# A change to a kernel

A Trainium2 kernel in raw Bass. Each change is traced through the code before it is run; then its result is given, and at the end why.

## The inputs

From the reference program:

~~~python
D_MODEL = 1024
BATCH = 1
SEQ = 512
DEPTH = 2
GRID_W = 64
CTX_LEN = 256
D_FF = 4 * D_MODEL
N_MOD = 6
MLA_HEADS = 8
QK_NOPE = 64
QK_ROPE = 32
QK_DIM = QK_NOPE + QK_ROPE
V_DIM = 64
MLA_WIDTH = MLA_HEADS * V_DIM
Q_LORA = 256
KV_LORA = 128
AXIS_DIM = QK_ROPE // 2
ROPE_THETA = 10000.0
Q_BLOCK = 128
SM_SCALE = 1.0 / math.sqrt(QK_DIM)
CONF_WIDTH = 256
CONF_K = 31
SC_WIDTH = 256
SC_K = 3
MIX_WIDTH = MLA_WIDTH + CONF_WIDTH + SC_WIDTH
Q_END = Q_LORA
KV_START = Q_END
KV_END = KV_START + KV_LORA
ROPE_END = KV_END + QK_ROPE
CONF_END = ROPE_END + 2 * CONF_WIDTH
IN_WIDTH = CONF_END + 3 * SC_WIDTH
EPS = 1e-6
DN_HEADS = 4
DN_DK = 128
DN_DV = 128
DN_CONV = 4
DN_CHUNK = 64
DN_WIDTH = DN_HEADS * DN_DV
POOL_WINDOWS = (2, 4, 8, 16)
POOL_GROUP = 128
POOL_WIDTH = POOL_GROUP * len(POOL_WINDOWS)
SA_HEADS = 4
SA_HEAD_DIM = 128
SA_WIDTH = SA_HEADS * SA_HEAD_DIM
IDX_HEADS = 4
IDX_DIM = 64
TOPK_MAX = 256
NORM_EPS = 1e-6
N_BRANCH = 3
BRANCH_WIDTH = 512
def setup_inputs(seed=0):
    out = dict(first_inputs(seed))
    for name, value in second_inputs(seed + 1).items():
        if name != "x":
            out[name + "_2"] = value
    return out
def setup_inputs(seed=0):
    import zlib
    import numpy as np
    out = dict(_drawn_inputs(seed))
    spreads = {}
    factors = {'g_q': 7.514,
     'conf_dw_b': 5.848,
     'conf_ln_g': 3.876,
     'conf_ln_b': 8.0,
     'norm_g_2': 3.262,
     'gate_b_2': 8.0,
     'dn_onorm_2': 8.0,
     'q_norm_2': 8.0,
     'k_norm_2': 8.0}
    for name, (base, spread) in spreads.items():
        noise = np.random.default_rng([zlib.crc32(name.encode()), seed]).standard_normal(out[name].shape)
        drawn = base * np.exp(spread * noise) if base else spread * noise
        out[name] = jnp.asarray(drawn.astype(out[name].dtype))
    for name, factor in factors.items():
        out[name] = (out[name] * factor).astype(out[name].dtype)
    return out
~~~

## The kernel

This version passes the check below. Parts that the changes do not touch are left out, as marked.

~~~python
import math
from contextlib import ExitStack
import numpy as np
import concourse.bass as bass
from concourse import mybir
L = 2
NH, QD = 8, 96
BIG = 1.0e30
SMALL = -3.0e38
MARK = -3.3e38
SM1 = 1.0 / math.sqrt(96.0)
SM2 = 128.0 ** -0.5
# ... lines 13 to 27 left out
        for key, cols in IN1[:1] if last_ctx else IN1:
# ... lines 29 to 54 left out
        for key in ("sm", "qa", "ka", "va", "za", "ub", "zb"):
# ... lines 56 to 60 left out
        for key in ("kc", "qc", "vc", "zc"):
# ... lines 62 to 130 left out
    def transpose(self, *a):
        COUNT[0] += 1
        return self.e.transpose(*a)
# ... lines 134 to 137 left out
class Engine:
    def __init__(self, eng, sem, chain, task):
        self.eng, self.sem, self.chain, self.seen, self.task = eng, sem, chain, {}, task
    def wait(self, *toks):
        for t in toks:
            if t is None:
                continue
            if isinstance(t, list):
                self.wait(*t)
                continue
            sem, value = t
            if self.seen.get(sem.name, 0) < value:
                self.seen[sem.name] = value
                self.eng.wait_ge(sem.h, value)
    def __call__(self, make, *waits):
        self.wait(*waits)
        if self.chain:
            self.wait(self.last())
        self.sem.n += 1
        make(self.eng).then_inc(self.sem.h, 1)
        self.task[0].lasts[self.sem.name] = (self.sem, self.sem.n)
        return (self.sem, self.sem.n)
    def quiet(self, make, *waits):
        self.wait(*waits)
        make(self.eng)
    def dma(self, make, sem, *waits):
        self.wait(*waits)
# ... lines 165 to 171 left out
        self.gb, self.small, self.st, self.lasts = banks, small, st, {}
class Scope:
    def __init__(self, arena, task):
        self.arena, self.task, self.held = arena, task, []
# ... lines 176 to 202 left out
def program(nc, a_wbig, a_wmod, a_x, a_ctx, a_cv, a_cols1, a_cols2, a_rows2, a_const, a_out, stop=None):
# ... lines 204 to 211 left out
    with ctx:
        names = [0]
        arena = Arena((nc.sbuf_base + 31) // 32 * 32, nc.sbuf_top // 32 * 32)
        task = [None]
# ... lines 216 to 218 left out
        def sb(shape, dt=f32, stack=None):
            names[0] += 1
            a, b, toks = arena.take(4 * int(np.prod(shape[1:])))
            (stack or whole).held.append((a, b))
            for e_ in (V, A, G, S):
                e_.wait(*toks)
            return nc.alloc_sbuf_tensor_at(f"t{names[0]}", shape, dt, offset=a)
        def sem(name):
            return Sem(ctx.enter_context(nc.semaphore(name)), name)
        V, A, G, P, S = (Engine(e, sem(n), n in ("s_v", "s_a", "s_g"), task) for e, n in ((nc.vector, "s_v"), (nc.scalar, "s_a"), (nc.gpsimd, "s_g"),
                                                        (nc.tensor, "s_p"), (nc.sync, "s_s")))
        P.eng = Px(P.eng)
        X = sb([128, 4, 1024])
        first = scope()
        XC = sb([128, 2, 1024], stack=first)
        AH, AL = sb([128, 8, 512], f32r), sb([128, 8, 512], f32r)
# ... lines 235 to 243 left out
        MODS = [sb([128, 48, 2], stack=first) for _ in range(L)]
        SA1S = [sb([128, 2, 8, 2], stack=first) for _ in range(L)]
        GPS = [sb([128, 2, 8, 2], stack=first) for _ in range(L)]
# ... lines 247 to 255 left out
        ident = con("ident")
# ... lines 257 to 262 left out
        task[0] = main
        def pair():
            sm = task[0].small
            n = next(n for n in sm if n % 2 == 0 and n + 1 in sm and not busy[n] and not busy[n + 1])
            sm.remove(n)
            sm.remove(n + 1)
            sm += [n, n + 1]
            busy[n] = busy[n + 1] = True
            return PS[:, 512 * n:512 * n + 1024], n, bfree[n] + bfree[n + 1]
        def free_pair(n, toks):
            for m in (n, n + 1):
                busy[m] = False
                bfree[m] = list(toks)
# ... lines 276 to 361 left out
        GAP = (8, 6, 4)
# ... lines 363 to 371 left out
        def gap(n):
            if task[0] is main:
                for _ in range(n):
                    next(fill["work"], None)
# ... lines 376 to 384 left out
        def gemm(key, mode, act, T, tiles, w, evac, ready):
            aH, aL = act
            nb = T // 128 if mode == "TM" else w // 128
            MARKS.append((key, COUNT[0]))
            GB, gfree = [BK[n] for n in task[0].gb], bfree
            for kh in range(tiles // 2):
                u = use(key)
                split(u)
                split(u + 1)
                if u + 2 < state["fetched"]:
                    split(u + 2)
                s, hi, lo, t1, t2 = split_of[u]
                hi3, lo3 = hi.rearrange("p (k n) -> p k n", k=2), lo.rearrange("p (k n) -> p k n", k=2)
                for k in range(2):
                    kk = 2 * kh + k
                    P.wait(t1, t2, ready[kk] if isinstance(ready, dict) else ready)
                    for b in range(nb):
                        if kk == 0:
                            P.wait(gfree[task[0].gb[b]])
                        for n, (wp, ap) in enumerate(((hi3, aH), (hi3, aL), (lo3, aH))):
                            if mode == "TM":
                                lhs, rhs = ap[:, kk, 128 * b:128 * b + 128], wp[:, k, :]
                                out = GB[b][:, 0:w]
                            else:
                                lhs, rhs = wp[:, k, 128 * b:128 * b + 128], ap[:, kk, 0:T]
                                out = GB[b][:, 0:T]
                            first, final = kk == 0 and n == 0, kk == tiles - 1 and n == 2
                            def mm(e, out=out, lhs=lhs, rhs=rhs, first=first, final=final):
                                return e.matmul(out, lhs, rhs, start=first, stop=final)
                            if n == 2 and (final or (k == 1 and b == nb - 1)):
                                tok = P(mm)
                            else:
                                P.quiet(mm)
                        if kk == tiles - 1:
                            gfree[task[0].gb[b]] = evac(b, GB[b], tok)
                        if b % 2:
                            tick()
                            if later and task[0] is main:
                                later.pop(0)()
                            yield
                w_free[s] = [tok]
            MARKS.append(("." + key, COUNT[0]))
            return tok
        def rstd(out, ss, n, inv, eps, *waits):
            t = V(lambda e: e.tensor_scalar(out, ss, inv, eps, ALU.mult, ALU.add), *waits)
            return G(lambda e: e.tensor_tensor(out, out, half[:, 0:n], ALU.pow), t)
        def sumsq(src, junk, out, *waits):
            return A(lambda e: e.activation(junk, src, ACT.Square, accum_out=out), *waits)
        t0 = G(lambda e: e.memset(half[:, :], -0.5))
        for e_ in (V, A, G, P):
            e_.wait(loaded)
        P.wait(t0)
        th = main.st[:, 0:16].rearrange("p (a b) -> p a b", a=8)
        t1 = A(lambda e: e.activation(th, SCV[:, :, :], ACT.Tanh, scale=0.5))
        t1 = V(lambda e: e.tensor_scalar(th, th, 0.5, 0.5, ALU.mult, ALU.add), t1)
        scv_ready = V(lambda e: e.tensor_tensor(SCV[:, :, :], SCV[:, :, :], th, ALU.mult), t1)
        def fence():
            toks = list(task[0].lasts.values())
            for e_ in (V, A, G, P):
                e_.wait(*toks)
        s_mod = [sem(f"s_mod{n}") for n in range(16)]
        modtok = {}
        def modulation(i, slots, lo, hi):
# ... lines 448 to 459 left out
            def turn(j, a):
                rw = rows[j % 2]
                B, bn, w0 = bank()
                P.wait(a, w0)
                used[j % 2] = P(lambda e: e.transpose(B[:, 0:2], rw[:, :], ident[0:2, 0:2]))
                t = A(lambda e: e.activation(MODS[i][:, j, :], B[:, 0:2], ACT.Identity, bias=bm[:, j:j + 1]),
# ... lines 466 to 471 left out
            for j in range(lo, hi):
                W, rw = ring[j % slots], rows[j % 2]
                B, bn, w0 = bank()
                P.wait(got[j], scv_ready, w0)
                for k in range(8):
                    def mm(e, k=k):
                        return e.matmul(B[0:2, 0:128], SCV[:, k, :], W[:, k, :], start=(k == 0), stop=(k == 7))
                    tok = P(mm) if k == 7 else P.quiet(mm)
                a = A(lambda e: e.activation(rw[:, :], B[0:2, 0:128], ACT.Copy), tok, used[j % 2])
# ... lines 481 to 489 left out
        def derived(i, j, t):
            out, m = modtok.setdefault(i, []), j // 24
            if j % 24 == 15:
                gp, sc_ = c1(("g_pre_mix", "g_pre_mlp")[m], i), MODS[i][:, 24 * m + 8:24 * m + 16, :]
                t = G(lambda e: e.tensor_scalar(SA1S[i][:, m, :, :], sc_, 1.0, None, ALU.add), t)
                out.append(G(lambda e: e.tensor_tensor(SA1S[i][:, m, :, :], SA1S[i][:, m, :, :],
                                                       gp.unsqueeze(2).to_broadcast([128, 8, 2]), ALU.mult), t))
            if j % 24 == 23:
                gq, gt = c1(("g_post_mix", "g_post_mlp")[m], i), MODS[i][:, 24 * m + 16:24 * m + 24, :]
                out.append(G(lambda e: e.tensor_tensor(GPS[i][:, m, :, :], gt,
                                                       gq.unsqueeze(2).to_broadcast([128, 8, 2]), ALU.mult), t))
        def first_modulation():
            sc = scope()
            W = [sb([128, 8, 128], stack=sc) for _ in range(16)]
            row = [sb([2, 512], stack=sc) for _ in range(2)]
# ... lines 505 to 514 left out
            for g in range(4):
                B, bn, w0 = bank()
                P.wait(scv_ready, w0)
                for j in range(4 * g, 4 * g + 4):
                    P.wait(got[j])
# ... lines 520 to 522 left out
                rw = row[g % 2]
                a = A(lambda e: e.activation(rw[:, :], B[0:2, :], ACT.Copy), tok, used[g % 2])
                free_bank(bn, a)
                B, bn, w0 = bank()
                P.wait(a, w0)
                for q in range(4):
                    used[g % 2] = P(lambda e: e.transpose(B[:, 2 * q:2 * q + 2], rw[:, 128 * q:128 * q + 128],
                                                          ident[0:2, 0:2]))
                t = V(lambda e: e.tensor_tensor(MODS[0][:, 4 * g:4 * g + 4, :],
                                                B[:, 0:8].rearrange("p (a b) -> p a b", b=2),
                                                bm[:, 4 * g:4 * g + 4].unsqueeze(2).to_broadcast([128, 4, 2]),
                                                ALU.add), used[g % 2])
                free_bank(bn, t)
                derived(0, 4 * g + 3, t)
            sc.close()
        def store_split(src, k, dst, tmp_free, *waits):
            h, l = dst
# ... lines 540 to 552 stand in the diff
            gap(GAP[2])
            xn = [sb([128, nt, 128], stack=stk) for _ in range(2)]
# ... lines 555 to 575 stand in the diff
                    e1 = A(lambda e: e.activation(f[:, :], B[:, 0:T], ACT.Identity, bias=shift(k),
                                                  scale=scale(k)), tok, tfree[k % 2])
                free_bank(bn, e1)
                ready[k] = store_split(f[:, :], k, (AH[:, k, 0:T], AL[:, k, 0:T]), None, e1, afree)
                gap(k < GAP[0])
                tfree[k % 2] = ready[k]
            return ready
        def row_of(col, stk, *waits):
            row = sb([128, 1024], stack=stk)
            Q, qn, w0 = pair()
            P.wait(w0, *waits)
            P.wait(modtok[0], modtok.get(1))
            for j in range(8):
                tok = P(lambda e: e.matmul(Q[:, 128 * j:128 * j + 128],
                                           col[:, j:j + 1].to_broadcast([128, 128]), ident, start=True, stop=True))
# ... lines 591 to 608 stand in the diff
            a = V(lambda e: e.tensor_tensor(ta, p1, co, ALU.mult), *waits)
            b = V(lambda e: e.tensor_tensor(tb, p2, si, ALU.mult))
            c = G(lambda e: e.tensor_tensor(tc, p2, co, ALU.mult), *waits)
            d = G(lambda e: e.tensor_tensor(td, p1, si, ALU.mult))
            u = V(lambda e: e.tensor_tensor(d1, ta, tb, ALU.subtract), a, b, c, d)
            return [u, V(lambda e: e.tensor_tensor(d2, tc, td, ALU.add), c, d)]
        def transposes(out, srcs, waits):
            P.wait(*waits)
            for j, (o, s_) in enumerate(zip(out, srcs)):
                f = (lambda e, o=o, s_=s_: e.transpose(o, s_, ident))
                if j < len(srcs) - 1:
                    P.quiet(f)
                else:
                    return P(f)
        def attention1(qtm, ktm, Vb, nk, nt, Z8, stk, finish, aside):
# ... lines 624 to 626 left out
            PT = [sb([128, nk * 128], stack=stk) for _ in range(2)]
            sm = task[0].st
            free_h, free_p, free_t, free_s = [[], []], [None] * 3, [None] * 2, [None] * 3
            nh = (nk + 1) // 2 * 128
            was = task[0].small
            task[0].small = list(range(8))
            kq = {}
            def load_head(h, last):
                b = h % 2
                Q, qn, w0 = pair()
                tok = transposes([Q[0:96, 128 * t:128 * t + 128] for t in range(nt)],
                                 [qtm[:, t, 96 * h:96 * h + 96] for t in range(nt)], [w0])
                eq = A(lambda e: e.activation(QT[b][:, :], Q[0:96, 0:128 * nt], ACT.Copy), tok, free_h[b])
                got, at = [eq], eq
                for k0 in range(0, nk, 4):
# ... lines 642 to 648 left out
                    got.append(at)
                if h < 2:
                    for k0 in range(0, nk, 4):
# ... lines 652 to 656 left out
                        got.append(at)
                free_pair(qn, [at, eq])
                kq[h] = got
            def logits(u):
                h, t = divmod(u, nt)
                b, n, m = h % 2, u % 3, u % 2
                Q, qn, w0 = pair()
                P.wait(w0, kq[h])
# ... lines 665 to 670 left out
                mx, nm, rs, ri = (sm[:, 32 + 4 * n + j:33 + 4 * n + j] for j in range(4))
                a = V(lambda e: e.tensor_reduce(mx, lg, AX.XY, ALU.max), tok, free_s[n])
                a = V(lambda e: e.tensor_scalar(nm, mx, -SM1, None, ALU.mult), a)
                te = A(lambda e: e.activation(PP[m][:, :].rearrange("p (a n) -> p a n", a=2), lg, ACT.Exp,
                                              bias=nm, scale=SM1, accum_out=rs), a, free_p[m])
                return Q, qn, te, rs, ri
            def turned(u, job):
                Q, qn, te, rs, ri = job
                n, m = u % 3, u % 2
                tn = V(lambda e: e.reciprocal(ri, rs), te)
# ... lines 681 to 684 left out
                ev = [A(lambda e: e.activation(PT[m][:, 0:c], Q[:, 0:c], ACT.Copy), tok, free_t[m])]
                if nk > 4:
                    ev.append(V(lambda e: e.tensor_copy(PT[m][:, 512:128 * nk], Q[:, 512:128 * nk]), tok, free_t[m]))
                return Q, qn, ev, ri, tn
            def valued(u, job):
                Q, qn, ev, ri, tn = job
                h, t = divmod(u, nt)
                m = u % 2
                P.wait(ev)
# ... lines 694 to 700 left out
                free_pair(qn, [o] + ev)
                return o
            P.wait(A.last(), V.last(), G.last())
# ... lines 704 to 719 left out
            task[0].small = was
        def mix1(i, s, x, nt, Z8, qtm, ktm, Vb, zT, zsc, last_ctx):
            T = 128 * nt
            t_off = 0 if s else 2
            rope = not s
            sub = scope()
            ready = prep(x, nt, lambda k: SA1S[i][:, 0, k, s:s + 1], lambda k: MODS[i][:, k, s:s + 1], sub, modtok[i])
            z = Z8[:, 0:416 * nt].rearrange("p (t n) -> p t n", t=nt)
            zt = []
            def ev_z(b, B, tok):
                t = A(lambda e: e.activation(z[:, b, 0:416], B[:, 0:416], ACT.Copy), tok)
                zt.append(t)
                return [t]
            yield from gemm("zt", "TM", (AH, AL), T, 8, 416, ev_z, ready)
            sub.close()
            sub = scope()
            sub2 = scope()
            J = sb([128, 256], stack=sub2)
# ... lines 738 to 770 left out
            if not last_ctx:
# ... lines 772 to 808 left out
                def ev_sc(b, B, tok):
# ... lines 810 to 818 left out
                    for k in range(1, 3):
                        t = V(lambda e, k=k: e.scalar_tensor_tensor(S2[:, c, :], H2[:, c, k:k + T], W3[:, c, k:k + 1],
                                                                    S2[:, c, :], ALU.mult, ALU.add), t)
                    hs[b] = t
                    return [hs[b]]
                yield from gemm("sc", "FM", (AH, AL), T, 8, 512, ev_sc, ready)
# ... lines 825 to 827 left out
                adone = yield from gemm("sb", "FM", (AH, AL), T, 8, 256, ev_sb, ready)
            co = con("r1c").rearrange("p (t h c) -> p t h c", t=4, h=2)
            si = con("r1s").rearrange("p (t h c) -> p t h c", t=4, h=2)
            if not last_ctx:
                us = [use("wq"), use("wq")]
                Wq = [RAW[u % NR][:, 0:768].rearrange("p (k n) -> p k n", k=2) for u in us]
                for t in range(nt):
                    Q, qn, w0 = pair()
                    P.wait(parts[us[0]], parts[us[1]], w0, zr)
                    for hf in range(2):
                        for k in range(2):
                            tok = P(lambda e: e.matmul(Q[:, 512 * hf:512 * hf + 384], zT[:, k, 128 * t:128 * t + 128],
                                                       Wq[hf][:, k, :], start=(k == 0), stop=(k == 1)))
                    ev = A(lambda e: e.activation(qtm[:, t, :].rearrange("p (a n) -> p a n", a=2),
                                                  Q[:, :].rearrange("p (a n) -> p a n", a=2)[:, :, 0:384], ACT.Copy), tok)
                    free_pair(qn, [ev])
                    if rope:
                        v = qtm[:, t, :].rearrange("p (h n) -> p h n", h=8)[:, :, 64:96]
                        v = v.rearrange("p h (b a c) -> p h b a c", b=2, a=2)
                        rotate((v[:, :, :, 0, :], v[:, :, :, 1, :]), v[:, :, :, 0, :], v[:, :, :, 1, :],
                               co[:, t, :, :].unsqueeze(1).to_broadcast([128, 8, 2, 8]),
                               si[:, t, :, :].unsqueeze(1).to_broadcast([128, 8, 2, 8]),
                               [x_[:, :, :, :] for x_ in rt], [ev, V.last(), G.last()])
# ... lines 851 to 854 left out
            for t in range(nt):
                Q, qn, w0 = pair()
                P.wait(parts[u], w0, zr)
                for hf in range(2):
                    tok = P(lambda e: e.matmul(Q[:, 512 * hf:512 * hf + 512], zT[:, 2, 128 * t:128 * t + 128],
                                               RAW[u % NR][:, 512 * hf:512 * hf + 512], start=True, stop=True))
                q3 = Q[:, :].rearrange("p (h n) -> p h n", h=8)
                k3 = ktm[:, t_off + t, 0:512].rearrange("p (h n) -> p h n", h=8)
                e1 = A(lambda e: e.activation(k3, q3[:, :, 0:64], ACT.Copy), tok)
                e2 = V(lambda e: e.tensor_copy(Vb[:, t_off + t, :].rearrange("p (h n) -> p h n", h=8),
                                               q3[:, :, 64:128]), tok, e1)
                free_pair(qn, [e1, e2])
            release_raw(u, tok)
            if last_ctx:
                sub2.close()
                sub.close()
# ... lines 871 to 876 left out
            def put(src, c0, t, *waits):
# ... lines 878 to 881 left out
                h, l = (x_[:, c0:c0 + 4, 128 * t:128 * t + 128] for x_ in (AH, AL))
                a = V(lambda e: e.tensor_tensor(v, B.rearrange("p (c n) -> p c n", c=4),
                                                g_br[:, c0:c0 + 4].unsqueeze(2).to_broadcast([128, 4, 128]),
# ... lines 885 to 890 left out
            def conv_tail():
                free = []
                for t in range(nt):
                    ts, s_ = slice(128 * t, 128 * t + 128), cst[:, t, :]
# ... lines 895 to 897 left out
                    a = A(lambda e: e.activation(m1[:, :], B, ACT.Copy), tok, free)
# ... lines 899 to 903 left out
                    a = G(lambda e: e.tensor_scalar(s_[:, 8:9], s_[:, 7:8], 1e-6, None, ALU.add), a)
# ... lines 905 to 908 left out
                    a = G(lambda e: e.tensor_tensor(u, u, G_ln[:, 1, :], ALU.add), a)
                    yield
                    c = A(lambda e: e.activation(m2[:, :], u, ACT.Tanh, scale=0.5), a)
                    a = G(lambda e: e.tensor_scalar(m2[:, :], m2[:, :], 0.5, 0.5, ALU.mult, ALU.add), c)
                    a = G(lambda e: e.tensor_tensor(u, u, m2[:, :], ALU.mult), a)
                    yield
                    c = sumsq(u, m2[:, :], s_[:, 9:10], a)
                    c = sumsq(v, m2[:, :], s_[:, 10:11], c)
                    a = G(lambda e: e.tensor_scalar(s_[:, 11:13], s_[:, 9:11], 1.0 / 256, 1e-6, ALU.mult, ALU.add), c)
# ... lines 918 to 923 left out
            def finish(t, o):
                src = at[:, t, :]
                B, bn, w0 = bank()
                ss, rr_ = cst[:, t, 13:14], cst[:, t, 14:15]
                a = sumsq(src, B, ss, o, w0)
                free_bank(bn, a)
                a = G(lambda e: e.tensor_scalar(rr_, ss, 1.0 / 512, 1e-6, ALU.mult, ALU.add), a)
                a = G(lambda e: e.tensor_tensor(rr_, rr_, half[:, 0:1], ALU.pow), a)
                a = V(lambda e: e.tensor_scalar(src, src, rr_, None, ALU.mult), a)
                put(src, 0, t, a)
            end_fill()
            asub = scope()
            at = Z8[:, 0:512 * nt].rearrange("p (t n) -> p t n", t=nt)
            tail = conv_tail()
            yield from attention1(qtm, ktm, Vb, 2 if s else 6, nt, at, asub, finish, tail)
            run(tail)
# ... lines 940 to 964 stand in the diff
            for g in range(4):
                done = {}
                for hf in range(2):
                    def ev(b, B, tok, hf=hf):
                        kk = 4 * hf + b
                        q = r[kk % 3]
                        a = A(lambda e: e.activation(q[:, :], B[:, 0:T], ACT.Relu), tok, rfree[kk % 3])
                        c = V(lambda e: e.tensor_tensor(q[:, :], q[:, :], q[:, :], ALU.mult), a)
                        done[kk] = store_split(q[:, :], kk, (BH[:, kk, :], BL[:, kk, :]), None, c, bfree)
                        rfree[kk % 3] = done[kk]
                        return [a]
                    yield from gemm("w1", "FM", (AH, AL), T, 8, 512, ev, ready)
                for hf in range(2):
                    def ev(b, B, tok, hf=hf, g=g):
                        y = Y[:, b, 512 * hf:512 * hf + 512]
                        if g == 0:
# ... lines 981 to 991 stand in the diff
            for i in range(L):
                B, bn, w0 = bank()
                P.wait(w0)
                for j, name in enumerate(("conf_ln_g", "conf_ln_b")):
                    for c in range(2):
                        col = c1(name, i)[:, c:c + 1].to_broadcast([128, 128])
                        tok = P(lambda e: e.matmul(B[:, 256 * j + 128 * c:256 * j + 128 * c + 128], col, ident,
                                                   start=True, stop=True))
                t = A(lambda e: e.activation(LN[i][:, :, :].rearrange("p a b -> p (a b)"), B[:, :], ACT.Copy), tok)
                free_bank(bn, t)
        def block1():
# ... lines 1003 to 1006 left out
            for e_ in (V, A, G):
                e_.wait((s_in, s_in.n))
            ln_rows()
            start_fill(modulation(0, 4, 16, 24), 0.25)
            for i in range(L):
# ... lines 1012 to 1014 left out
                own = scope()
                Z8 = sb([128, 1024], stack=own)
                qtm = sb([128, 2, 768], stack=own)
                zsc = scope()
                zT = sb([128, 3, 256], stack=zsc)
                if i == 0:
                    ready = yield from mix1(i, 1, XC, 2, Z8, qtm, ktm, Vb, zT, zsc, False)
                    sub = scope()
# ... lines 1023 to 1030 stand in the diff
                zsc.close()
                own.close()
                if i == 0:
                        own = scope()
                Z8 = sb([128, 2048], stack=own)
                qtm = sb([128, 4, 768], stack=own)
                zsc = scope()
                zT = sb([128, 3, 512], stack=zsc)
                ready = yield from mix1(i, 0, X, 4, Z8, qtm, ktm, Vb, zT, zsc, False)
                own.close()
                stk.close()
                stk = scope()
                y = sb([128, 4, 1024], stack=stk)
# ... lines 1044 to 1051 stand in the diff
                if i == 0:
                    fill["rate"] = MR
                    yield from mlp(i, 1, XC, 2)
                yield from mlp(i, 0, X, 4)
                end_fill()
                if stop == f"mlp{i}":
                    return
        def silu_psum(dst, B, tok, *waits):
            a = A(lambda e: e.activation(dst, B, ACT.Tanh, scale=0.5), tok, *waits)
            b = G(lambda e: e.tensor_scalar(dst, dst, 0.5, 0.5, ALU.mult, ALU.add), a)
            return V(lambda e: e.tensor_tensor(dst, B, dst, ALU.mult), b)
        hgb = []
        def gates(i, n, hf, GT, gt, ready, gfree_):
            bt = hgb[i][:, :]
            def ev_g(b, B, tok):
                c = A(lambda e: e.activation(GT[:, b, :], B, ACT.Tanh, scale=0.5,
                                             bias=bt[:, 8 * n + 4 * hf + b:8 * n + 4 * hf + b + 1]), tok,
                      gfree_.get(b))
                gt[b] = G(lambda e: e.tensor_scalar(GT[:, b, :], GT[:, b, :], 0.5, 0.5, ALU.mult, ALU.add), c)
                return [c]
            yield from gemm("gate", "FM", (AH, AL), 512, 8, 512, ev_g, ready)
        def branch(first, hf, GT, gt, M, Y, yready, mt):
            gf = {}
            def ev_b(b, B, tok):
                m = M[:, 4 * hf + b, :]
                if first:
                    gf[b] = mt[4 * hf + b] = V(lambda e: e.tensor_tensor(m, B, GT[:, b, :], ALU.mult), tok, gt[b])
                    return [gf[b]]
                a = V(lambda e: e.tensor_tensor(GT[:, b, :], B, GT[:, b, :], ALU.mult), tok, gt[b])
                gf[b] = mt[4 * hf + b] = V(lambda e: e.tensor_tensor(m, m, GT[:, b, :], ALU.add), a, mt[4 * hf + b])
                return [a]
            yield from gemm("br", "FM", Y, 512, 4, 512, ev_b, yready)
            return gf
        def delta_in(i, F, ready):
            sub = scope()
            U = sb([128, 4, 515], stack=sub)
# ... lines 1088 to 1092 left out
            tmp, tfree = [sb([128, 512], stack=sub) for _ in range(2)], [None, None]
            for n, key in enumerate(("qa", "ka", "va")):
                def ev(b, B, tok, n=n):
                    a = A(lambda e: e.activation(U[:, b, 3:515], B[:, :], ACT.Copy), tok, ufree[b])
# ... lines 1097 to 1102 left out
                def conv(n, b, a):
                    f, w = F[n][:, b, :], cw[:, 4 * n + b, :]
                    t = V(lambda e: e.tensor_scalar(f, U[:, b, 0:512], w[:, 0:1], None, ALU.mult), a, tz)
                    for k in range(1, 4):
                        t = V(lambda e, k=k: e.scalar_tensor_tensor(f, U[:, b, k:k + 512], w[:, k:k + 1], f,
                                                                    ALU.mult, ALU.add), t)
                    ufree[b] = t
                def silu(n, b):
                    f, q = F[n][:, b, :], tmp[b % 2][:, :]
                    c = A(lambda e: e.activation(q, f, ACT.Tanh, scale=0.5), ufree[b], tfree[b % 2])
                    t = G(lambda e: e.tensor_scalar(q, q, 0.5, 0.5, ALU.mult, ALU.add), c)
                    tfree[b % 2] = V(lambda e: e.tensor_tensor(f, f, q, ALU.mult), t)
                yield from gemm(key, "FM", (AH, AL), 512, 8, 512, ev, ready)
            flush()
            sub.close()
        def delta(i, F, SM, SZ, za):
# ... lines 1119 to 1125 left out
            tbe = V(lambda e: e.tensor_scalar(be[:, :, :], be[:, :, :], 0.5, 0.5, ALU.mult, ALU.add), a)
            t = V(lambda e: e.tensor_tensor(gg[:, :, :], SM[:, :, 4:8],
                                            r2("dt_bias_2", i).unsqueeze(1).to_broadcast([128, 4, 4]), ALU.add))
# ... lines 1129 to 1133 left out
            t = V(lambda e: e.scalar_tensor_tensor(gg[:, :, :], gg[:, :, :], 0.0, gt[:, :, :], ALU.max, ALU.add), c)
            t = V(lambda e: e.tensor_tensor(gg[:, :, :], gg[:, :, :],
                                            ea[:, :].unsqueeze(1).to_broadcast([128, 4, 4]), ALU.mult), t)
# ... lines 1137 to 1144 left out
            def bc(col):
                return col.unsqueeze(2).to_broadcast([128, 4, 128])
            def mask(ap):
                return ap.unsqueeze(1).to_broadcast([128, 4, 128])
            def mm4(o, lhs, rhs, *waits):
                P.wait(*waits)
                for h in range(4):
                    def mm(e, h=h):
                        return e.matmul(o[:, 128 * h:128 * h + 128], lhs[:, h, :], rhs[:, h, :], start=True, stop=True)
                    tok = P(mm) if h == 3 else P.quiet(mm)
                return tok
            def turn4(o, src, *waits):
                return transposes([o[:, 128 * h:128 * h + 128] for h in range(4)], [src[:, h, :] for h in range(4)],
                                  list(waits))
            def rstd_g(out, ss, inv, *waits):
                t = G(lambda e: e.tensor_scalar(out, ss, inv, 1e-6, ALU.mult, ALU.add), *waits)
# ... lines 1161 to 1165 left out
            def chunk(n, D, s_):
                cs = slice(128 * n, 128 * n + 128)
                qT, kT, vb = (F[j][:, :, cs] for j in range(3))
                kn, T, Lm, LT, AT, TT, X = (D[j] for j in range(7))
                GR = T
                prev = list(task[0].lasts.values())
# ... lines 1172 to 1188 left out
                P.wait(w0)
# ... lines 1190 to 1247 left out
                for s in range(1, 7):
# ... lines 1249 to 1257 left out
                    def mmh(o, lhs, rhs, odd, *waits):
                        P.wait(*waits)
# ... lines 1260 to 1303 left out
                P.wait(w0, tqg, tv, tAT)
# ... lines 1305 to 1328 left out
            def lane(ns):
                D = [h4(sb([128, 512], stack=stk)[:, :]) for _ in range(7)]
# ... lines 1331 to 1338 left out
        def pooling(i, SZ, ready):
# ... lines 1340 to 1347 left out
            def ev(b, B, tok):
# ... lines 1349 to 1382 left out
        def sparse_in(i, SM, SZ, KT, QT, VV, IQ, IK, wi, ready, ya):
            sub = scope()
# ... lines 1385 to 1390 left out
            def heads(key, TM, gname):
# ... lines 1392 to 1394 left out
                def ev(b, B, tok):
# ... lines 1396 to 1404 left out
                def squares(b, a):
                    ss, rr_ = sm[:, 4 * b:4 * b + 4], sm[:, 16 + 4 * b:20 + 4 * b]
# ... lines 1407 to 1411 left out
                def scaled(b):
                    tm = TM[:, b, :].rearrange("p (h n) -> p h n", h=4)
                    rr_ = sm[:, 16 + 4 * b:20 + 4 * b]
                    a = V(lambda e: e.tensor_tensor(tm, tm, rr_.unsqueeze(2).to_broadcast([128, 4, 128]), ALU.mult),
                          got[b])
                    sqf[1 + b] = a
                    got[b] = V(lambda e: e.tensor_tensor(tm, tm, g, ALU.mult), a)
# ... lines 1419 to 1461 left out
        def sparse(i, SZ, KT, QT, VV, IQ, IK, wi, out):
# ... lines 1463 to 1468 left out
            PP, PT = sb([128, 2, 512], stack=stk), sb([128, 2, 512], stack=stk)
# ... lines 1470 to 1472 left out
            def select(t):
                nk, sc, bias = 128 * (t + 1), scs[0], biases[t % 2]
                cs = slice(128 * t, 128 * t + 128)
# ... lines 1476 to 1501 left out
            def attend(t):
                nk, bias = 128 * (t + 1), biases[t % 2]
                cs = slice(128 * t, 128 * t + 128)
                for hp in range(2):
# ... lines 1506 to 1511 left out
                    mx, nm, rs, ri = (sm[:, 16 + 2 * j:18 + 2 * j] for j in range(4))
# ... lines 1513 to 1516 left out
                    a = V(lambda e: e.tensor_reduce(mx, PP[:, :, 0:nk], AX.X, ALU.max), a)
                    a = G(lambda e: e.tensor_scalar(nm, mx, -SM2, None, ALU.mult), a)
                    for j in range(2):
                        te = A(lambda e: e.activation(PP[:, j, 0:nk], PP[:, j, 0:nk], ACT.Exp, bias=nm[:, j:j + 1],
                                                      scale=SM2, accum_out=rs[:, j:j + 1]), a)
                    yield
                    tr = V(lambda e: e.reciprocal(ri, rs), te)
                    for j in range(2):
# ... lines 1525 to 1527 left out
                        e_ = A(lambda e: e.activation(PT[:, j, 0:nk], B[:, 0:nk], ACT.Copy), tk, free["t"])
# ... lines 1529 to 1532 left out
                    P.wait(w0, e_)
# ... lines 1534 to 1539 left out
                    a = V(lambda e: e.tensor_tensor(O[:, 256 * hp:256 * hp + 256].rearrange("p (h n) -> p h n", h=2),
                                                    B[:, 0:256].rearrange("p (h n) -> p h n", h=2),
                                                    ri.unsqueeze(2).to_broadcast([128, 2, 128]), ALU.mult),
                          tk, tr, free["o"])
# ... lines 1544 to 1548 left out
                ty = V(lambda e: e.tensor_tensor(SZ[:, :, cs], B.rearrange("p (h n) -> p h n", h=4), SZ[:, :, cs],
                                                 ALU.mult), free["o"])
                free_bank(bn, ty)
                out.append(ty)
# ... lines 1553 to 1563 left out
        def to_branch(SZ, Y, waits):
            return {c: store_split(SZ[:, c, :], c, (Y[0][:, c, :], Y[1][:, c, :]), None, waits) for c in range(4)}
        def block2():
            first.close()
            for i in range(L):
                hgb.append(sb([128, 24]))
                t = V(lambda e: e.tensor_scalar(hgb[i][:, :], c2("gate_b_2", i), 0.5, None, ALU.mult))
                A.wait(t)
            for i in range(L):
# ... lines 1573 to 1578 left out
                sub = scope()
                ready = prep(X, 4, lambda k: c2("norm_g_2", i)[:, k:k + 1], None, sub, [])
                def ev_s(b, B, tok):
                    return [A(lambda e: e.activation(SM[:, b, :], B[:, 0:332], ACT.Copy), tok)]
                yield from gemm("sm", "TM", (AH, AL), 512, 8, 332, ev_s, ready)
                sub.close()
# ... lines 1585 to 1588 left out
                def pool_part():
                    def ev_za(b, B, tok):
                        za.append(silu_psum(SZ[:, b, :], B, tok))
                        return [za[-1]]
                    yield from gemm("za", "FM", (AH, AL), 512, 8, 512, ev_za, ready)
                    sub, zsc = scope(), scope()
                    SZ1 = sb([128, 4, 512], stack=zsc)
                    pt = yield from pooling(i, SZ1, ready)
                    Y = [sb([128, 4, 512], f32r, sub) for _ in range(2)]
                    yr = to_branch(SZ1, Y, list(pt.values()))
                    zsc.close()
                    GT = sb([128, 4, 512], stack=sub)
                    gf = {}
                    for hf in range(2):
                        gt = {}
                        yield from gates(i, 1, hf, GT, gt, ready, gf)
                        gf = yield from branch(True, hf, GT, gt, M, Y, yr, mt)
                    sub.close()
# ... lines 1607 to 1614 left out
                yield from sparse_in(i, SM, SZ, KT, QT, VV, IQ, IK, wi[:, :, :], ready, list(yra.values()))
# ... lines 1616 to 1619 left out
                def gate_part():
                    sub = scope()
                    GT = sb([128, 4, 512], stack=sub)
                    gf = {}
                    for hf in range(2):
                        gt = {}
                        yield from gates(i, 0, hf, GT, gt, ready, gf)
                        gf = yield from branch(False, hf, GT, gt, M, YA, yra, mt)
                    sub.close()
                    ysc.close()
                    for hf in range(2):
                        g2[hf] = (sb([128, 4, 512], stack=gsc), {})
                        yield from gates(i, 2, hf, g2[hf][0], g2[hf][1], ready, {})
                both(gate_part(), sparse(i, SZ, KT, QT, VV, IQ, IK, wi[:, :, :], yc), R2_)
                asc.close()
                Y = [sb([128, 4, 512], f32r, gsc) for _ in range(2)]
                yr = to_branch(SZ, Y, yc)
                for hf in range(2):
                    yield from branch(False, hf, g2[hf][0], g2[hf][1], M, Y, yr, mt)
                mr = {k: store_split(M[:, k, :], k, (AH[:, k, :], AL[:, k, :]), None, mt[k], P.last())
                      for k in range(8)}
                gsc.close()
# ... lines 1642 to 1648 stand in the diff
                    return
        R1, R2_, MR, LATE = 0.6, 0.4, 0.1, 0
        if stop != "b2only":
            run(block1())
        else:
            load_rest()
            for e_ in (V, A, G):
                e_.wait((s_in, s_in.n))
# ... lines 1657 to 1660 left out
        if stop is None or stop[0] in "bl":
# ... lines 1662 to 1664 left out
        S.wait(V.last(), A.last(), G.last(), P.last())
        t = S.dma(lambda e: e.dma_start(a_out.rearrange("b (t p) d -> p (b t) d", p=128), X[:, :, :]), s_out)
        S.wait(t)
        for p in s_raw:
            if p.n:
                S.wait((p, p.n))
def pack(inputs):
    a = {k: np.asarray(v) for k, v in inputs.items()}
    def unit(u):
        _, name, index, row, tiles, cols = u
# ... lines 1675 to 1677 left out
        m = np.concatenate([m[row:row + 128 * tiles, c0:c1] for c0, c1 in cols], axis=1)
# ... lines 1679 to 1701 left out
def kernel(**inputs):
# ... lines 1703 to 1706 left out
    args = [nc.dram_tensor(k, v.shape, mybir.dt.from_np(v.dtype), kind="ExternalInput").ap()
            for k, v in arrays.items()]
    args.append(nc.dram_tensor("out_0", (1, 512, 1024), mybir.dt.float32, kind="ExternalOutput").ap())
# ... lines 1710 to 1712 left out
~~~

## The check

Each version is built for the chip and then run in the instruction-level simulator with its race detector on. The run must end, and the outputs must be finite and agree with the reference within bounds. A version can fail by a data race, a semaphore race, a deadlock, NaN or inf, wrong values, a read of memory that it has not written, or a refusal by the build. The simulator fills memory that was never written with NaN and refuses most reads of bytes that still belong to an earlier tile.

## Change 1, to the kernel above

~~~diff
--- before.py
+++ after.py
@@ -540,13 +540,16 @@
             t1 = V(lambda e: e.tensor_copy(h, src), *waits)
             t2 = G(lambda e: e.tensor_tensor(l, src, h.bitcast(f32), ALU.subtract), t1, *waits)
             return [t1, t2]
+        rs = sb([128, 16], stack=first)
+        written = {}
         def prep(x, nt, scale, shift, stk, afree):
             T = 128 * nt
             A.wait(afree)
             J, jn, w0 = pair()
             tk = None
             for t in range(nt):
-                tk = sumsq(x[:, t, :], J[:, :], task[0].st[:, t:t + 1], w0 if t == 0 else None)
+                tk = sumsq(x[:, t, :], J[:, :], task[0].st[:, t:t + 1], w0 if t == 0 else None,
+                           written.get((id(x), t)))
             free_pair(jn, [tk])
             r = task[0].st[:, 8:8 + nt]
             tr = rstd(r, task[0].st[:, 0:nt], nt, 1.0 / 1024, 1e-6, tk)
@@ -555,21 +558,20 @@
             tm = [sb([128, T], stack=stk) for _ in range(2)]
             xfree, tfree = [None, None], [[], []]
             ready = {}
+            xt = {}
+            def scaled(k):
+                y = xn[k % 2]
+                xt[k] = V(lambda e: e.tensor_tensor(y[:, :, :], x[:, :, 128 * k:128 * k + 128],
+                                                    r.unsqueeze(2).to_broadcast([128, nt, 128]), ALU.mult),
+                          tr, xfree[k % 2])
+            scaled(0)
             for k in range(8):
                 y, f = xn[k % 2], tm[k % 2]
-                a = V(lambda e: e.tensor_tensor(y[:, :, :], x[:, :, 128 * k:128 * k + 128],
-                                                r.unsqueeze(2).to_broadcast([128, nt, 128]), ALU.mult),
-                      tr, xfree[k % 2])
                 B, bn, w0 = bank()
-                P.wait(a, w0)
-                for t in range(nt):
-                    def tp(e, t=t):
-                        return e.transpose(B[:, 128 * t:128 * t + 128], y[:, t, :], ident)
-                    if t < nt - 1:
-                        P.quiet(tp)
-                    else:
-                        tok = P(tp)
-                xfree[k % 2] = tok
+                tok = xfree[k % 2] = transposes([B[:, 128 * t:128 * t + 128] for t in range(nt)],
+                                                [y[:, t, :] for t in range(nt)], [xt[k], w0])
+                if k < 7:
+                    scaled(k + 1)
                 if shift is None:
                     e1 = A(lambda e: e.activation(f[:, :], B[:, 0:T], ACT.Copy, scale=scale(k)), tok, tfree[k % 2])
                 else:
@@ -591,18 +593,21 @@
             t = A(lambda e: e.activation(row[:, :], Q[:, :], ACT.Copy), tok)
             free_pair(qn, [t])
             return row, t
-        def residual(x, y, nt, row, trow, stk, ready):
-            J, jn, w0 = pair()
+        def residual(x, y, nt, row, trow, halves):
+            gap(GAP[1])
+            ss = rs[:, 0:2 * nt].rearrange("p (t h) -> p t h", h=2)
+            r = rs[:, 8:8 + nt]
+            a = V(lambda e: e.tensor_tensor(r, ss[:, :, 0], ss[:, :, 1], ALU.add), halves)
+            tr = rstd(r, r, nt, 1.0 / 1024, 1e-6, a)
             for t in range(nt):
-                tk = sumsq(y[:, t, :], J[:, :], task[0].st[:, t:t + 1], w0 if t == 0 else None, ready)
-            free_pair(jn, [tk])
-            gap(GAP[1])
-            r = task[0].st[:, 8:8 + nt]
-            tr = rstd(r, task[0].st[:, 0:nt], nt, 1.0 / 1024, 1e-6, tk)
-            for t in range(nt):
-                a = V(lambda e: e.scalar_tensor_tensor(y[:, t, :], y[:, t, :], r[:, t:t + 1], row[:, :],
-                                                       ALU.mult, ALU.mult), tr, trow)
-                V(lambda e: e.tensor_tensor(x[:, t, :], x[:, t, :], y[:, t, :], ALU.add), a)
+                if row is None:
+                    a = V(lambda e: e.scalar_tensor_tensor(x[:, t, :], y[:, t, :], r[:, t:t + 1], x[:, t, :],
+                                                           ALU.mult, ALU.add), tr)
+                else:
+                    a = V(lambda e: e.scalar_tensor_tensor(y[:, t, :], y[:, t, :], r[:, t:t + 1], row[:, :],
+                                                           ALU.mult, ALU.mult), tr, trow)
+                    a = V(lambda e: e.tensor_tensor(x[:, t, :], x[:, t, :], y[:, t, :], ALU.add), a)
+                written[(id(x), t)] = a
         def rotate(dst, p1, p2, co, si, tmp, waits):
             d1, d2 = dst
             ta, tb, tc, td = tmp
@@ -940,25 +945,24 @@
             asub.close()
             sub.close()
             return {k: done[k // 4 * 4] for k in range(8)}
-        def project(key, nt, y, ready, act=None):
+        def project(key, nt, y, ready, row, trow):
             yt = []
             for hf in range(2):
                 def ev(b, B, tok):
-                    if b % 2:
-                        t = A(lambda e: e.activation(y[:, b, 512 * hf:512 * hf + 512], B[:, :], ACT.Copy), tok)
-                    else:
-                        t = V(lambda e: e.tensor_copy(y[:, b, 512 * hf:512 * hf + 512], B[:, :]), tok)
-                    yt.append(t)
-                    return [t]
-                yield from gemm(key, "TM", act or (AH, AL), 128 * nt, 8, 512, ev, ready)
+                    cs = slice(512 * hf, 512 * hf + 512)
+                    t = V(lambda e: e.tensor_tensor(y[:, b, cs], B[:, :], row[:, cs], ALU.mult), tok, trow)
+                    a = A(lambda e: e.activation(B[:, :], B[:, :], ACT.Square,
+                                                 accum_out=rs[:, 2 * b + hf:2 * b + hf + 1]), t)
+                    yt.extend([t, a])
+                    return [t, a]
+                yield from gemm(key, "TM", (AH, AL), 128 * nt, 8, 512, ev, ready)
             return yt
         def mlp(i, s, x, nt):
             T = 128 * nt
             stk = scope()
-            row, trow = row_of(GPS[i][:, 1, :, s], stk)
+            ready = prep(x, nt, lambda k: SA1S[i][:, 1, k, s:s + 1], lambda k: MODS[i][:, 24 + k, s:s + 1], stk, modtok[i])
             BH, BL = sb([128, 8, T], f32r, stk), sb([128, 8, T], f32r, stk)
             Y = sb([128, nt, 1024], stack=stk)
-            ready = prep(x, nt, lambda k: SA1S[i][:, 1, k, s:s + 1], lambda k: MODS[i][:, 24 + k, s:s + 1], stk, modtok[i])
             r = [sb([128, T], stack=stk) for _ in range(3)]
             rfree = [None] * 3
             bfree, cnt = None, 0
@@ -981,11 +985,17 @@
                             ytok[(b, hf)] = V(lambda e: e.tensor_copy(y, B[:, :]), tok)
                         else:
                             ytok[(b, hf)] = V(lambda e: e.tensor_tensor(y, B[:, :], y, ALU.add), tok, ytok[(b, hf)])
-                        return [ytok[(b, hf)]]
+                        t = ytok[(b, hf)]
+                        if g == 3:
+                            ytok[(b, hf)] = A(lambda e: e.activation(B[:, :], y, ACT.Square,
+                                                                     accum_out=rs[:, 2 * b + hf:2 * b + hf + 1]), t)
+                        return [t, ytok[(b, hf)]]
                     if g == 0 and hf == 0:
                         ytok = {}
                     bfree = yield from gemm("w2", "TM", (BH, BL), T, 8, 512, ev, done)
-            residual(x, Y, nt, row, trow, stk, list(ytok.values()))
+                if g == 0:
+                    row, trow = row_of(GPS[i][:, 1, :, s], stk)
+            residual(x, Y, nt, row, trow, list(ytok.values()))
             stk.close()
         LN = [sb([128, 2, 256], stack=first) for _ in range(L)]
         def ln_rows():
@@ -1023,8 +1033,8 @@
                     y = sb([128, 2, 1024], stack=sub)
                     row, trow = row_of(GPS[i][:, 0, :, 1], sub)
                     start_fill(modulation(0, 4, 24, 48), 0.2)
-                    yt = yield from project("wo", 2, y, ready)
-                    residual(XC, y, 2, row, trow, sub, yt)
+                    yt = yield from project("wo", 2, y, ready, row, trow)
+                    residual(XC, y, 2, None, None, yt)
                     sub.close()
                 else:
                     yield from mix1(i, 1, XC, 2, Z8, qtm, ktm, Vb, zT, zsc, True)
@@ -1044,8 +1054,8 @@
                 row, trow = row_of(GPS[i][:, 0, :, 0], stk)
                 if i == 0:
                     start_fill(modulation(1, 6, 0, 48), 0.0)
-                yt = yield from project("wo", 4, y, ready)
-                residual(X, y, 4, row, trow, stk, yt)
+                yt = yield from project("wo", 4, y, ready, row, trow)
+                residual(X, y, 4, None, None, yt)
                 stk.close()
                 if stop == f"mix{i}":
                     return
@@ -1642,7 +1652,8 @@
                 for hf in range(2):
                     def ev(b, B, tok):
                         xs = X[:, b, 512 * hf:512 * hf + 512]
-                        return [V(lambda e: e.tensor_tensor(xs, xs, B, ALU.add), tok)]
+                        written[(id(X), b)] = t = V(lambda e: e.tensor_tensor(xs, xs, B, ALU.add), tok)
+                        return [t]
                     yield from gemm("wout", "TM", (AH, AL), 512, 8, 512, ev, mr)
                 base.close()
                 if stop == f"l{i}":
~~~

### Trace

1. Hunks in order.
 - `prep`: adds `rs` (128x16 fp32, scope `first`) and the dict `written`. `sumsq` gets an extra wait. The scaling of slice k+1 into `xn` moves ahead of the evacuation of slice k, and `transposes` replaces the inline loop.
 - `residual`: takes half-row sums from `rs[:, 0:2*nt]`, puts the rstd in `rs[:, 8:8+nt]`, has a branch without `row`, and records `written`.
 - `project`: multiplies by `row` on evacuation and squares bank `B` in place, with `accum_out` in `rs`.
 - `mlp`: `prep` moves before BH, BL and Y; `row_of` moves after g == 0; at g == 3 a Square writes `B` and `rs`.
 - `block1`: the two callers pass `row, trow` to `project`.
 - `block2`: `wout` records `written`.

2. Arithmetic of `project` plus `residual`. Before: y = B, r = rstd(sum of y²), x += y·r·row. Now y = B·row, the sum is of B² from the raw bank, and x = y·r + x. These are equal only if the Square sees B before any scaling. V writes `y[:, b, cs]`, not B, so B is still raw when A squares it.
 For nt=4, b=3, hf=1 the column is 2·3+1 = 7. `rearrange("p (t h) -> p t h", h=2)` puts column 7 at t=3, h=1. The halves add to 1024 elements, matching `1.0 / 1024`. For nt=2 the columns are 0 to 3. Values agree.

3. Can A overwrite B while V reads it? The Square carries wait `t`, the token of the V multiply reading B. `return [t, a]` becomes `gfree`, so the next matmul group on that bank waits for both. The Trainium skill's PSUM page makes two engines on one bank and quadrant a collision, reads included; here V, then A, then P are separated by semaphores.
 ScalarE may read and write fp32 in PSUM, and `accum_out` goes to SBUF in fp32. Operands are legal.

4. Does `row` exist when `project` reads it? In both callers `row_of(GPS[i][:, 0, :, ...])` stands before `project`, and the V multiply waits `trow`, A's copy token. The row is 1024 wide and `cs` is 0:512, then 512:1024.

5. `rs` reuse. A writes columns 0:8 in a later `project` or `mlp`, while an earlier `residual` on V read them. Each new Square waits `t`, a V token issued after that read; V is a chained engine (`if self.chain: self.wait(self.last())`), so t complete implies the old read complete.
 Columns 8:12: V add, V tensor_scalar, G pow with wait, V use with `tr`. The next V add comes after those uses in the chain, and G's pow was already waited on. First reads: every column read was accumulated by an ev of the same phase (4 banks × 2 halves = 8 for nt=4). In `mlp` these come from g == 3 only, for both hf. Nothing is read unwritten.

6. `residual` waits. `halves` in `project` is `yt`, all V and A tokens. In `mlp`, `ytok` at g == 3 holds the A tokens, replacing V tokens. The in-place write of `y` by `scalar_tensor_tensor` follows A's read of y, because the first V add waited on those A tokens. V's own y writes precede by the chain. `trow` is still waited on in the row branch.

7. `prep` after the removed `row_of` in `mlp`. What went with it: a P wait on `modtok`, A's wait on a P token, and a scope allocation.
 - Is x finished before A squares it? The last V write per t is in `written[(id(x), t)]`, and `sumsq` waits it. `id` is that of X or XC, persistent handles passed unchanged. On the first pass the entry is None; loading is covered by `e_.wait((s_in, s_in.n))`.
 - Is AH free of earlier readers? The last `wo` matmul of hf=1 has token tok for b = nt-1, and the V evacuation waits it. TensorE matmuls complete in program order per the skill's tensor page, so V is past all AH reads before `h` is written. G's write of AL waits t1. For the second `mlp`, V's w2 evacuations wait on P tokens later than every w1 matmul.
 - Does A see SA1S and MODS? `A.wait(afree)` with `modtok[i]` stands, and `end_fill()` in the preceding `mix1` has emitted `modulation(0, 4, 24, 48)`.

8. Loop of `prep`. `scaled(0)` writes xn[0] after `tr`. k=0: P waits xt[0], transposes, xfree[0]=tok; `scaled(1)` writes xn[1], xfree[1]=None. k=1: P waits xt[1], xfree[1]=tok; `scaled(2)` waits xfree[0] from k=0. k=4: `scaled(5)` waits xfree[1] set at k=3. k=7: no further call. Each buffer is rewritten only after its transposes. Last transposes return a token through `P(f)`, and `w0` is a list that `wait` expands.

9. `row_of` after g == 0. It uses `pair()` from main's `small`, at a point where no main gemm is open. Could those banks still hold w2 results being evacuated? `gfree` is `bfree` itself, and `pair` returns `bfree[n] + bfree[n + 1]`, which P waits; afterwards `free_pair` leaves A's token for the next user of those banks.
 Could the modulation fill hold the banks? `prep` in the same function also calls `pair()` with the fill live, and `busy` marks separate holders. `P.wait(modtok[0], modtok.get(1))` waits only on tokens of G instructions already issued, whose producers lie earlier in P's stream, so no cycle forms. `row` gets its first write from A and is read in `residual` after `trow`.

10. Space. `mlp` has the same set in `stk`: row 4 KiB, BH/BL/Y 16 KiB each, xn and tm 8 KiB, r 6 KiB for nt=4; only order differs. `rs` adds 64 bytes. `Arena.take` and several base allocations are left out, so fragmentation cannot be settled.

11. Does the fill disturb the shared names? `gap` runs modulation, whose shown writes are MODS, SA1S, GPS and rows, not `rs`. The locals `rs` in `logits` and `attend` are assigned in their own scopes. `first.close()` releases `rs` before block 2, where no shown line calls `residual`.
 Block 2's first `prep` reads X with A: `written` has the `mlp` tokens. Later layers have the `wout` tokens, per b, and b equals t in TM mode, each holding the last hf=1 write.

12. Weighing. No printed line shows an unordered access or changed value. The riskiest new access is A's in-place Square on a bank V reads, closed by wait `t` and `return [t, a]`; next is AH rewritten without the former `row_of`, closed by V's evacuation wait on the last `wo` token. The residue is the changed allocation order in an arena not printed. The forecast is that the version passes.

Verdict before the run: it passes the check (chance of passing: 85 in 100).

### Result

The version passed the check.

## Why change 1 passed

A near version failed with a data race:

~~~text
RaceCondition: Single-core race (core 0)
WRITE(t1_49) without proper synchronization with prior op READ(t1_49) which is Activation instruction #861, but this WRITE is only synchronized with Activation instructions through #860.
Prior Instruction I-16963 : ACT Activation wait:S[s_a]>=860 out=[dt.float32@ps_set+2048:[[4096, 128], [1, 1024]], dt.float32@t26_74_set:[[64, 128], [1, 1]]] in=[dt.float32@t1_49_set:[[4096, 128], [1, 1024]], 0, 1, 0] func=ActivationFunctionType.Square  update:S[s_a]++1
[cut]
~~~

From that version to this one:

~~~diff
--- before.py
+++ after.py
@@ -541,4 +541,6 @@
             t2 = G(lambda e: e.tensor_tensor(l, src, h.bitcast(f32), ALU.subtract), t1, *waits)
             return [t1, t2]
+        rs = sb([128, 16], stack=first)
+        written = {}
         def prep(x, nt, scale, shift, stk, afree):
             T = 128 * nt
@@ -547,5 +549,6 @@
             tk = None
             for t in range(nt):
-                tk = sumsq(x[:, t, :], J[:, :], task[0].st[:, t:t + 1], w0 if t == 0 else None)
+                tk = sumsq(x[:, t, :], J[:, :], task[0].st[:, t:t + 1], w0 if t == 0 else None,
+                           written.get((id(x), t)))
             free_pair(jn, [tk])
             r = task[0].st[:, 8:8 + nt]
@@ -591,5 +594,4 @@
             free_pair(qn, [t])
             return row, t
-        rs = sb([128, 16], stack=first)
         def residual(x, y, nt, row, trow, halves):
             gap(GAP[1])
@@ -600,10 +602,11 @@
             for t in range(nt):
                 if row is None:
-                    V(lambda e: e.scalar_tensor_tensor(x[:, t, :], y[:, t, :], r[:, t:t + 1], x[:, t, :],
-                                                       ALU.mult, ALU.add), tr)
+                    a = V(lambda e: e.scalar_tensor_tensor(x[:, t, :], y[:, t, :], r[:, t:t + 1], x[:, t, :],
+                                                           ALU.mult, ALU.add), tr)
                 else:
                     a = V(lambda e: e.scalar_tensor_tensor(y[:, t, :], y[:, t, :], r[:, t:t + 1], row[:, :],
                                                            ALU.mult, ALU.mult), tr, trow)
-                    V(lambda e: e.tensor_tensor(x[:, t, :], x[:, t, :], y[:, t, :], ALU.add), a)
+                    a = V(lambda e: e.tensor_tensor(x[:, t, :], x[:, t, :], y[:, t, :], ALU.add), a)
+                written[(id(x), t)] = a
         def rotate(dst, p1, p2, co, si, tmp, waits):
             d1, d2 = dst
@@ -1650,5 +1653,6 @@
                     def ev(b, B, tok):
                         xs = X[:, b, 512 * hf:512 * hf + 512]
-                        return [V(lambda e: e.tensor_tensor(xs, xs, B, ALU.add), tok)]
+                        written[(id(X), b)] = t = V(lambda e: e.tensor_tensor(xs, xs, B, ALU.add), tok)
+                        return [t]
                     yield from gemm("wout", "TM", (AH, AL), 512, 8, 512, ev, mr)
                 base.close()
~~~

The easiest break is the first Square of `prep` in `mlp`. With `row_of` moved behind `g == 0` and `prep` moved before BH, BL and Y, nothing allocates between `residual` and that read: `xn` and `tm` come later, `A.wait(afree)` carries only modulation tokens, and `w0` only bank tokens. ScalarE could then read `x` before `residual` on VectorE has finished writing it. Here `written[(id(x), t)] = a` records the last V write of each row block, and `sumsq` waits on `written.get((id(x), t))`.

The near version lacked both. Its message shows Activation #861, a Square over 1024 elements of `t1_49` (row pitch 4096, which fits `X`) into `ps_set`, with `S[s_a]>=860` as the only wait printed on it; other waits are issued as separate `wait_ge` calls, and the near code has none on the V write of `x` before this read. The writer is cut, so the V write in `residual` is likely, not named; the read got ahead of a write that stands earlier in the code.

In the kernel before the change, `row_of` stood first, and its `sb` made A wait on the tokens of the space it took; that these covered the V writes is likely, since `Scope` and `Arena` are left out. The deciding rule comes from the code and the message: engines run independently, as the Trainium skill says, and each cross-engine read needs a wait that covers its last writer.

On a chip. No chip run of this version is shown, and a pass in the simulator leaves that open.

The trace in hindsight. The forecast was right. Step 7 decided it: it listed the scope allocation that left with `row_of`, asked whether `x` is finished before A squares it, and closed that with `written`. Step 12 ranked the in-place Square on a bank as the riskiest access; the near run shows that the `x` read was the one that broke without its line. Step 10 left the placement in the unprinted arena open; the pass settles it for this build. Step 2's columns, step 8's buffer trips and step 10's sizes recount correctly.

To carry over. When a block that allocates is moved behind a cross-engine read, list the waits its allocation placed on the reading engine, and check that the read still has a wait that covers its last writer.
